# Scheduling of the early gate products on the tensor engine around the attention loop of both layers

A Trainium2 kernel in raw Bass, reviewed for correctness before it was run.

## The reference

~~~python
import jax
import jax.numpy as jnp
from jax import lax
import numpy as np
D_MODEL = 1024
BATCH = 1
SEQ = 256
DEPTH = 2
CTX_LEN = 256
GRID_W = 64
EPS = 1e-6
MLA_HEADS = 4
MLA_Q_RANK = 256
MLA_KV_RANK = 128
MLA_NOPE = 64
MLA_ROPE = 32
MLA_V = 64
ROPE_BASE = 10000.0
Q_BLOCK = 128
NA_HEADS = 4
NA_DIM = 64
NA_KR = 8
NA_KC = 16
ML_HEADS = 4
ML_QK = 64
ML_V = 128
ML_CHUNK = 128
N_EXPERTS = 16
D_EXPERT = 1024
EC_FACTOR = 2
MLA_W = MLA_HEADS * MLA_V
NA_W = NA_HEADS * NA_DIM
ML_W = ML_HEADS * ML_V
IN_SIZES = (MLA_Q_RANK, MLA_KV_RANK, MLA_ROPE,
            NA_W, NA_W, NA_W,
            ML_HEADS * ML_QK, ML_HEADS * ML_QK, ML_W, ML_W, 4 * ML_HEADS,
            3 * D_MODEL)
D_IN = sum(IN_SIZES)
kernel_name = 'hybrid_mla_natten_mlstm_ecmoe_diffusion'
def rmsnorm(x, g):
    xf = x.astype(jnp.float32)
    xf = xf * lax.rsqrt(jnp.mean(jnp.square(xf), axis=-1, keepdims=True) + EPS)
    return (xf * g.astype(jnp.float32)).astype(x.dtype)
def split_in(z):
    offs = np.cumsum(IN_SIZES)[:-1].tolist()
    return jnp.split(z, offs, axis=-1)
def rope_2d(n):
    t = jnp.arange(n)
    pos = jnp.stack([t // GRID_W, t % GRID_W], axis=-1).astype(jnp.float32)
    nf = MLA_ROPE // 4
    inv = ROPE_BASE ** (-jnp.arange(nf, dtype=jnp.float32) / nf)
    ang = pos[..., None] * inv
    return jnp.cos(ang), jnp.sin(ang)
def apply_rope_2d(x, cos, sin):
    xs = x.reshape(x.shape[:-1] + (2, 2, MLA_ROPE // 4))
    x1, x2 = xs[..., 0, :], xs[..., 1, :]
    cos, sin = cos.astype(x.dtype), sin.astype(x.dtype)
    out = jnp.stack([x1 * cos - x2 * sin, x1 * sin + x2 * cos], axis=-2)
    return out.reshape(x.shape)
def mla_queries(cq, g_q, w_uq, cos, sin):
    q = jnp.einsum('bnr,rhe->bnhe', rmsnorm(cq, g_q), w_uq)
    q_nope, q_rope = q[..., :MLA_NOPE], q[..., MLA_NOPE:]
    if cos is not None:
        q_rope = apply_rope_2d(q_rope, cos[:, None], sin[:, None])
    return jnp.concatenate([q_nope, q_rope], axis=-1)
def mla_keys_values(ckv, kr, g_kv, w_ukv, cos, sin):
    kv = jnp.einsum('bnr,rhe->bnhe', rmsnorm(ckv, g_kv), w_ukv)
    k_nope, v = kv[..., :MLA_NOPE], kv[..., MLA_NOPE:]
    if cos is not None:
        kr = apply_rope_2d(kr, cos, sin)
    k_rope = jnp.broadcast_to(kr[:, :, None, :], k_nope.shape[:3] + (MLA_ROPE,))
    return jnp.concatenate([k_nope, k_rope], axis=-1), v
def block_attention(q, k, v):
    B, n, H, E = q.shape
    scale = E ** -0.5
    qb = jnp.moveaxis(q.reshape(B, n // Q_BLOCK, Q_BLOCK, H, E), 1, 0)
    def one_block(q_blk):
        s = jnp.einsum('bqhe,bkhe->bhqk', q_blk, k).astype(jnp.float32) * scale
        p = jax.nn.softmax(s, axis=-1).astype(v.dtype)
        return jnp.einsum('bhqk,bkhv->bqhv', p, v)
    o = lax.map(one_block, qb)
    return jnp.moveaxis(o, 0, 1).reshape(B, n, H, v.shape[-1])
def neighbourhood_attention(q, k, v, k_ctx, v_ctx, rpb):
    B, n, H, d = q.shape
    rows = n // GRID_W
    kr = min(NA_KR, rows)
    scale = d ** -0.5
    grid = lambda t: t.reshape(B, rows, GRID_W, H, d)
    qg, kg, vg = grid(q), grid(k), grid(v)
    cols = jnp.arange(GRID_W)
    col_idx = jnp.clip(cols - NA_KC // 2, 0, GRID_W - NA_KC)[:, None] + jnp.arange(NA_KC)[None, :]
    dc = col_idx - cols[:, None]
    n_loc = kr * NA_KC
    def one_row(r):
        rs = jnp.clip(r - kr // 2, 0, rows - kr)
        q_r = lax.dynamic_index_in_dim(qg, r, axis=1, keepdims=False)
        k_win = lax.dynamic_slice_in_dim(kg, rs, kr, axis=1)[:, :, col_idx]
        v_win = lax.dynamic_slice_in_dim(vg, rs, kr, axis=1)[:, :, col_idx]
        dr = rs + jnp.arange(kr) - r
        bias = rpb[:, dr[:, None, None] + NA_KR - 1, dc[None] + NA_KC - 1]
        bias = jnp.transpose(bias, (0, 2, 1, 3)).reshape(H, GRID_W, n_loc).astype(jnp.float32)
        s_loc = jnp.einsum('bwhd,biwjhd->bhwij', q_r, k_win).reshape(B, H, GRID_W, n_loc)
        s_ctx = jnp.einsum('bwhd,bchd->bhwc', q_r, k_ctx)
        s = jnp.concatenate([s_loc.astype(jnp.float32) * scale + bias,
                             s_ctx.astype(jnp.float32) * scale], axis=-1)
        p = jax.nn.softmax(s, axis=-1).astype(v.dtype)
        p_loc = p[..., :n_loc].reshape(B, H, GRID_W, kr, NA_KC)
        return (jnp.einsum('bhwij,biwjhd->bwhd', p_loc, v_win)
                + jnp.einsum('bhwc,bchd->bwhd', p[..., n_loc:], v_ctx))
    o = lax.map(one_row, jnp.arange(rows))
    return jnp.moveaxis(o, 0, 1).reshape(B, n, H, d)
def mlstm_scan(q, k, v, i_pre, f_pre, state, with_out):
    B, H, n, _ = q.shape
    nc = n // ML_CHUNK
    chunks = lambda t: jnp.moveaxis(t.reshape((B, H, nc, ML_CHUNK) + t.shape[3:]), 2, 0)
    tri = jnp.tril(jnp.ones((ML_CHUNK, ML_CHUNK), dtype=bool))
    def step(carry, inp):
        C, nv, m = carry
        qc, kc, vc, ic, fc = inp
        b = jnp.cumsum(jax.nn.log_sigmoid(fc), axis=-1)
        bL = b[..., -1]
        w_log = bL[..., None] - b + ic
        m_new = jnp.maximum(bL + m, jnp.max(w_log, axis=-1))
        decay = jnp.exp(bL + m - m_new)
        w = jnp.exp(w_log - m_new[..., None])
        C_new = decay[..., None, None] * C + jnp.einsum('bhs,bhsv,bhsk->bhvk', w, vc, kc)
        n_new = decay[..., None] * nv + jnp.einsum('bhs,bhsk->bhk', w, kc)
        new = (C_new, n_new, m_new)
        if not with_out:
            return new, None
        d_log = jnp.where(tri, b[..., :, None] - b[..., None, :] + ic[..., None, :], -jnp.inf)
        inter = b + m[..., None]
        m_t = jnp.maximum(inter, jnp.max(d_log, axis=-1))
        a = jnp.exp(inter - m_t)
        s = jnp.einsum('bhtk,bhsk->bhts', qc, kc) * jnp.exp(d_log - m_t[..., None])
        num = a[..., None] * jnp.einsum('bhvk,bhtk->bhtv', C, qc) + jnp.einsum('bhts,bhsv->bhtv', s, vc)
        den = a * jnp.einsum('bhk,bhtk->bht', nv, qc) + jnp.sum(s, axis=-1)
        h = num / jnp.maximum(jnp.abs(den), jnp.exp(-m_t))[..., None]
        return new, h
    state, hs = lax.scan(step, state, (chunks(q), chunks(k), chunks(v), chunks(i_pre), chunks(f_pre)))
    if not with_out:
        return state, None
    return state, jnp.moveaxis(hs, 0, 2).reshape(B, H, n, ML_V)
def mlstm_bidir(mq, mk, mv, mg, mq_c, mk_c, mv_c, mg_c, b_ml, ctx_out):
    def prep(q, k, v, g):
        B, n, _ = q.shape
        th = lambda t, dd: jnp.transpose(t.reshape(B, n, ML_HEADS, dd), (0, 2, 1, 3)).astype(jnp.float32)
        gates = jnp.transpose((g + b_ml).astype(jnp.float32).reshape(B, n, 4, ML_HEADS), (2, 0, 3, 1))
        return th(q, ML_QK), th(k, ML_QK) * (ML_QK ** -0.5), th(v, ML_V), gates
    q, k, v, g = prep(mq, mk, mv, mg)
    qc, kc, vc, gc = prep(mq_c, mk_c, mv_c, mg_c)
    B = q.shape[0]
    zero = (jnp.zeros((B, ML_HEADS, ML_V, ML_QK), jnp.float32),
            jnp.zeros((B, ML_HEADS, ML_QK), jnp.float32),
            jnp.zeros((B, ML_HEADS), jnp.float32))
    fl = lambda t: jnp.flip(t, axis=2)
    s_f, hc_f = mlstm_scan(qc, kc, vc, gc[0], gc[1], zero, ctx_out)
    _, h_f = mlstm_scan(q, k, v, g[0], g[1], s_f, True)
    s_b, hc_b = mlstm_scan(fl(qc), fl(kc), fl(vc), fl(gc[2]), fl(gc[3]), zero, ctx_out)
    _, h_b = mlstm_scan(fl(q), fl(k), fl(v), fl(g[2]), fl(g[3]), s_b, True)
    h = jnp.transpose(h_f + fl(h_b), (0, 2, 1, 3))
    if not ctx_out:
        return h, None
    return h, jnp.transpose(hc_f + fl(hc_b), (0, 2, 1, 3))
def mlstm_output(h, o, g_ml):
    hn = rmsnorm(h, g_ml.reshape(ML_HEADS, ML_V)).reshape(o.shape[:2] + (ML_W,))
    return hn.astype(o.dtype) * jax.nn.sigmoid(o)
def merge(a, b, m, gates, w_br_mla, w_br_na, w_br_ml, w_out):
    g_a, g_b, g_m = jnp.split(jax.nn.sigmoid(gates), 3, axis=-1)
    flat = lambda t: t.reshape(t.shape[:2] + (-1,))
    y = g_a * (flat(a) @ w_br_mla) + g_b * (flat(b) @ w_br_na) + g_m * (m @ w_br_ml)
    return y @ w_out
def token_mixers(h, hc, w_in, g_q, g_kv, w_uq, w_ukv, rpb, b_ml, g_ml,
                 w_br_mla, w_br_na, w_br_ml, w_out, ctx_out):
    n = h.shape[1]
    (cq, ckv, kr, nq, nk, nv, mq, mk, mv, mo, mg, bg) = split_in(h @ w_in)
    (cq_c, ckv_c, kr_c, nq_c, nk_c, nv_c, mq_c, mk_c, mv_c, mo_c, mg_c, bg_c) = split_in(hc @ w_in)
    cos, sin = rope_2d(n)
    k_c, v_c = mla_keys_values(ckv_c, kr_c, g_kv, w_ukv, None, None)
    k_l, v_l = mla_keys_values(ckv, kr, g_kv, w_ukv, cos, sin)
    a = block_attention(mla_queries(cq, g_q, w_uq, cos, sin),
                        jnp.concatenate([k_c, k_l], axis=1), jnp.concatenate([v_c, v_l], axis=1))
    nh = lambda t: t.reshape(t.shape[:2] + (NA_HEADS, NA_DIM))
    b = neighbourhood_attention(nh(nq), nh(nk), nh(nv), nh(nk_c), nh(nv_c), rpb)
    m, m_c = mlstm_bidir(mq, mk, mv, mg, mq_c, mk_c, mv_c, mg_c, b_ml, ctx_out)
    y = merge(a, b, mlstm_output(m, mo, g_ml), bg, w_br_mla, w_br_na, w_br_ml, w_out)
    if not ctx_out:
        return y, None
    a_c = block_attention(mla_queries(cq_c, g_q, w_uq, None, None), k_c, v_c)
    b_c = block_attention(nh(nq_c), nh(nk_c), nh(nv_c))
    y_c = merge(a_c, b_c, mlstm_output(m_c, mo_c, g_ml), bg_c, w_br_mla, w_br_na, w_br_ml, w_out)
    return y, y_c
def expert_choice_ffn(h, w_router, w1, w3, w2):
    B, n, _ = h.shape
    cap = EC_FACTOR * n // N_EXPERTS
    aff = jax.nn.softmax((h @ w_router).astype(jnp.float32), axis=-1)
    g, idx = lax.top_k(jnp.swapaxes(aff, 1, 2), cap)
    bidx = jnp.arange(B)[:, None, None]
    xs = h[bidx, idx]
    hid = jax.nn.silu(jnp.einsum('becd,edf->becf', xs, w1)) * jnp.einsum('becd,edf->becf', xs, w3)
    y = jnp.einsum('becf,efd->becd', hid, w2) * g[..., None].astype(h.dtype)
    return jnp.zeros_like(h).at[bidx, idx].add(y)
def setup_inputs(seed: int = 0) -> dict:
    key = jax.random.key(seed)
    ks = iter(jax.random.split(key, 32))
    nrm = lambda shape, scale: jax.random.normal(next(ks), shape, jnp.float32) * scale
    L, D = DEPTH, D_MODEL
    f_bias = jnp.linspace(3.0, 6.0, ML_HEADS)
    gate_base = jnp.concatenate([jnp.zeros(ML_HEADS), f_bias, jnp.zeros(ML_HEADS), f_bias])
    return {
        'x': nrm((BATCH, SEQ, D), 1.0),
        'c': nrm((BATCH, D), 1.0),
        'ctx': nrm((BATCH, CTX_LEN, D), 1.0),
        'c_ctx': nrm((D,), 1.0),
        'w_mod': nrm((L, D, 6 * D), 0.5 * D ** -0.5),
        'b_mod': nrm((L, 6 * D), 0.02),
        'g_pre1': 1.0 + nrm((L, D), 0.02),
        'g_post1': 1.0 + nrm((L, D), 0.02),
        'g_pre2': 1.0 + nrm((L, D), 0.02),
        'g_post2': 1.0 + nrm((L, D), 0.02),
        'w_in': nrm((L, D, D_IN), D ** -0.5),
        'g_q': 1.0 + nrm((L, MLA_Q_RANK), 0.02),
        'g_kv': 1.0 + nrm((L, MLA_KV_RANK), 0.02),
        'w_uq': nrm((L, MLA_Q_RANK, MLA_HEADS, MLA_NOPE + MLA_ROPE), MLA_Q_RANK ** -0.5),
        'w_ukv': nrm((L, MLA_KV_RANK, MLA_HEADS, MLA_NOPE + MLA_V), MLA_KV_RANK ** -0.5),
        'rpb': nrm((L, NA_HEADS, 2 * NA_KR - 1, 2 * NA_KC - 1), 0.1),
        'b_ml_gates': gate_base + nrm((L, 4 * ML_HEADS), 0.1),
        'g_ml': 1.0 + nrm((L, ML_W), 0.02),
        'w_br_mla': nrm((L, MLA_W, D), MLA_W ** -0.5),
        'w_br_na': nrm((L, NA_W, D), NA_W ** -0.5),
        'w_br_ml': nrm((L, ML_W, D), ML_W ** -0.5),
        'w_out': nrm((L, D, D), D ** -0.5),
        'w_router': nrm((L, D, N_EXPERTS), D ** -0.5),
        'w_e1': nrm((L, N_EXPERTS, D, D_EXPERT), D ** -0.5),
        'w_e3': nrm((L, N_EXPERTS, D, D_EXPERT), D ** -0.5),
        'w_e2': nrm((L, N_EXPERTS, D_EXPERT, D), D_EXPERT ** -0.5),
    }
def reference(x, c, ctx, c_ctx, w_mod, b_mod, g_pre1, g_post1, g_pre2, g_post2, w_in, g_q, g_kv,
              w_uq, w_ukv, rpb, b_ml_gates, g_ml, w_br_mla, w_br_na, w_br_ml, w_out,
              w_router, w_e1, w_e3, w_e2):
    xc = ctx
    for l in range(DEPTH):
        ctx_out = l < DEPTH - 1
        mod = jax.nn.silu(c) @ w_mod[l] + b_mod[l]
        mod_c = jax.nn.silu(c_ctx) @ w_mod[l] + b_mod[l]
        sh1, sc1, gt1, sh2, sc2, gt2 = jnp.split(mod[:, None, :], 6, axis=-1)
        shc1, scc1, gtc1, shc2, scc2, gtc2 = jnp.split(mod_c, 6, axis=-1)
        h = rmsnorm(x, g_pre1[l]) * (1.0 + sc1) + sh1
        hc = rmsnorm(xc, g_pre1[l]) * (1.0 + scc1) + shc1
        y, y_c = token_mixers(h, hc, w_in[l], g_q[l], g_kv[l], w_uq[l], w_ukv[l], rpb[l],
                              b_ml_gates[l], g_ml[l], w_br_mla[l], w_br_na[l], w_br_ml[l],
                              w_out[l], ctx_out)
        x = x + gt1 * rmsnorm(y, g_post1[l])
        h2 = rmsnorm(x, g_pre2[l]) * (1.0 + sc2) + sh2
        x = x + gt2 * rmsnorm(expert_choice_ffn(h2, w_router[l], w_e1[l], w_e3[l], w_e2[l]), g_post2[l])
        if ctx_out:
            xc = xc + gtc1 * rmsnorm(y_c, g_post1[l])
            hc2 = rmsnorm(xc, g_pre2[l]) * (1.0 + scc2) + shc2
            xc = xc + gtc2 * rmsnorm(expert_choice_ffn(hc2, w_router[l], w_e1[l], w_e3[l], w_e2[l]), g_post2[l])
    return x
_drawn_inputs = setup_inputs
def setup_inputs(seed=0):
    import zlib
    import numpy as np
    out = dict(_drawn_inputs(seed))
    spreads = {}
    factors = {'g_post2': 3.091, 'g_q': 7.716, 'g_kv': 2.715, 'rpb': 5.281}
    for name, (base, spread) in spreads.items():
        noise = np.random.default_rng([zlib.crc32(name.encode()), seed]).standard_normal(out[name].shape)
        drawn = base * np.exp(spread * noise) if base else spread * noise
        out[name] = jnp.asarray(drawn.astype(out[name].dtype))
    for name, factor in factors.items():
        out[name] = (out[name] * factor).astype(out[name].dtype)
    return out
~~~

## The kernel before

This version passed the check below.

Parts that the change does not touch are left out, as marked.

~~~python
from contextlib import ExitStack
import numpy as np
import concourse.bass as bass
from concourse import mybir
F32 = mybir.dt.float32
ALU = mybir.AluOpType
ACT = mybir.ActivationFunctionType
AX = mybir.AxisListType
P = 128
D = 1024
KD = D // P
CTX = 256
SEQ = 256
T = CTX + SEQ
EPS = 1e-6
NEG = -1e30
GRID_W = 64
HEADS = 4
Q_RANK = 256
NOPE = 64
ROPE = 32
QK = NOPE + ROPE
NA_KR, NA_KC = 8, 16
RPB_R, RPB_C = 2 * NA_KR - 1, 2 * NA_KC - 1
ML_V = 128
N_EXP = 16
CAP = 32
GROUP = P // CAP
SLOTS = 7
SLOT = 2048
BLK = SLOT // KD
C_CQ, C_CKV, C_NQ, C_NK, C_NV = 0, 256, 416, 672, 928
C_MQ, C_MK, C_MV, C_MO, C_MG, C_BG = 1184, 1440, 1696, 2208, 2720, 2736
MOD_GROUPS = [(l, g) for l in range(2) for g in range(3)]
# ... lines 35 to 69 left out
    hot_ready=16, rows_scaled=16, weighted=4, gathered=16, gt_tr=4, gt_ready=4, xs_lat=8, xs_ctx=8, silu=N_EXP,
    hid_ready=N_EXP, hid_tr=N_EXP, hidT_ready=N_EXP, y_taken=N_EXP,
    scattered=32, ya_added=25, post2_squared=4,
)
def before(name, l):
    return LAYER0[name] * l
SUMMED = [{2: 6, 3: 15}, {5: 6}]
FIRST_SUMMED = [(0, 1), (2,), (3,), (4, 5), (6, 7), (), ()]
def mods_summed(l, u):
    return [(o, u - first) for o, first in SUMMED[l].items() if first <= u < first + KD]
def weight_loads(layer):
    loads = [("mod", *MOD_GROUPS[0], k) for k in range(KD)] if layer == 0 else []
    for c, ks in zip((C_MQ, C_MK, C_MV, C_MV + BLK, C_NQ, C_NK, C_NV), FIRST_SUMMED):
        if c in (C_NQ, C_NV):
            loads.append(("max", layer, int(c == C_NV)))
        loads.append(("in", layer, c, BLK))
        if layer == 0:
            loads += [("mod", *MOD_GROUPS[1], k) for k in ks]
    loads += [("in", layer, C_CKV, C_NQ - C_CKV)]
    loads += [("in", layer, c, BLK) for c in (C_CQ, C_MO, C_MO + BLK)]
    loads += [("in", layer, C_BG + m * D, BLK) for m in range(3)]
    loads += [("branch", layer, jp) for jp in range(2)]
    for jp in range(KD // 2):
        for m in range(3):
            if jp:
                loads += [("in", layer, C_BG + m * D + jp * BLK, BLK)]
            step = 3 * jp + m
            for u in (2 * step - 1, 2 * step):
                loads += [("mod", *MOD_GROUPS[o], k) for o, k in mods_summed(layer, u)]
        if 1 <= jp < KD // 2 - 1:
            loads += [("branch", layer, jp + 1)]
    loads += [("out", layer, nb) for nb in range(D // BLK)]
    return loads
def ring_loads(layer):
    return [w for w in weight_loads(layer) if w[0] != "branch"]
PROJECTIONS = ["gate_parts", "mq0", "gate_rows", "mq1", "mk0", "mk1", *(f"mv{h}{t}" for h in range(2) for t in range(4)),
      "nq0", "nq1", "nk0", "nk1", *(f"nv{t}" for t in range(4)), "ckv", "kr_parts", "cq0", "cq1", "kr", "ckv_sum", "cq_sum",
      "mo0", "mo1", *(f"q{h}" for h in range(HEADS)), "k0", "k1", *(f"v{t}" for t in range(4)), "mo2", "mo3"]
PROJECTION_BANK, BANK_USED_BY = [], []
def _assign_banks():
    turn = 0
    for name in 2 * PROJECTIONS:
        if name[:2] in ("nq", "nk", "nv"):
            b = 7
        else:
            b = turn % 4
            turn += 1
        same = [i for i, c in enumerate(PROJECTION_BANK) if c == b]
        BANK_USED_BY.append(same[-1] if same else None)
        PROJECTION_BANK.append(b)
_assign_banks()
def pj_index(l, name):
    if l == 0 and name in ("gate_parts", "mq0"):
        return int(name == "gate_parts")
    return l * len(PROJECTIONS) + PROJECTIONS.index(name)
GROUPS = N_EXP // GROUP
EXPERT_LOADS = []
for _e in range(N_EXP + 1):
    if _e < N_EXP:
        EXPERT_LOADS += [(_e, m, q) for m in range(2) for q in range(4)]
    if _e:
        EXPERT_LOADS += [(_e - 1, 2, q) for q in range(4)]
BASE = []
_n = 0
for _l in range(2):
    BASE.append(_n)
    _n += len(ring_loads(_l)) + len(EXPERT_LOADS)
SPARE = [{14: "yg", 17: "xst1", 20: "ya0", 23: "ya1", 56: "mix0", 72: "mix1", 88: "mix2", 104: "mix3", 120: "held", 136: "mixer_consts"},
         {2: "ctx_rows", 5: "mixer_consts", 8: "old_rows", 11: "ya0", 14: "mix0", 17: "yg", 20: "mix1", 23: "mix2",
          26: "mix3", 29: "merged_end", 32: "ya1", 35: "gains", 38: "held"}]
SPARE_ORDER = [[120, 56, 72, 88, 104, 20, 136], [23, 14, 17], [2, 5, 38, 8, 11], [14, 20, 23, 26], [29, 32, 17, 35]]
SLOT_OF, PREVIOUS, USE = [], [], []
def _assign_slots():
    turn, last, count = 0, {}, {f"mix{i}": 2 for i in range(4)}
    for l in range(2):
        spare = [None] * len(ring_loads(l)) + [SPARE[l].get(j) for j in range(len(EXPERT_LOADS))]
        for name in spare:
            slot = name
            if name is None:
                slot, turn = turn % SLOTS, turn + 1
            count[slot] = count.get(slot, 0) + 1
            PREVIOUS.append(last.get(slot))
            last[slot] = len(SLOT_OF)
            SLOT_OF.append(slot)
            USE.append(count[slot])
_assign_slots()
EARLY_ORDER = ("P1", "P2", "P6", "P5", "P7", "P3", "P4")
LATE_ORDER = ("P1", "P2", "P5", "P6", "P3", "P4", "P7")
EARLY, BLOCKS = 3, 12
L_TOKENS = (T, SEQ)
def gate_block(l, n):
    return BASE[l] + ring_loads(l).index(("in", l, C_BG + n % 3 * D + n // 3 * BLK, BLK))
def order_of(n):
    return EARLY_ORDER if n < EARLY else LATE_ORDER
def product_done(l, n, name):
    return before("products", l) + 7 * n + 1 + order_of(n).index(name)
def added_before(l, n):
    return before("gate_added", l) + (3 * n if n <= EARLY else 3 * EARLY + 4 * (n - EARLY))
def product_banks(n):
    if n < EARLY:
        return ((6, 7, 7), (7, 6, 6))[n % 2]
    return n % 2, 2, 5
def early_products(l, i):
    nu = len(Layer(l).units)
    if l:
        return 4 * max(2, 7 * EARLY * i // nu)
    return max(8, 28 * EARLY * i // nu)
def ended(l, i):
    first = early_products(l, i) if i else 0
    return [divmod(p, 7) for p in range(7 * EARLY) if first <= 4 * p + 3 < early_products(l, i + 1)]
def branch_bank(u):
    return 3 + u % 2
def max_load(layer, u):
    return BASE[layer] + ring_loads(layer).index(("max", layer, u // 4))
def issue_order(l):
    order = [(w, None) for w in weight_loads(l)]
    experts = [(("expert", l, *a), j) for j, a in enumerate(EXPERT_LOADS)]
    def pick(js):
        return [experts[j] for j in js]
    ring = [e for e in experts if e[1] not in SPARE[l]]
    if l == 0:
        mods = [(("mod4", l, k), None) for k in range(KD)]
        order += mods[:4] + ring[:3] + mods[4:] + pick(SPARE_ORDER[0]) + ring[3:7] + pick(SPARE_ORDER[1]) + ring[7:]
        return order
    return order[:-4] + pick(SPARE_ORDER[2][:3]) + order[-4:] + pick(SPARE_ORDER[2][3:]) + ring[:3] + pick(SPARE_ORDER[3]) + \
        ring[3:7] + pick(SPARE_ORDER[4]) + ring[7:]
def expert_load(l, e, m, q):
    return BASE[l] + len(ring_loads(l)) + EXPERT_LOADS.index((e, m, q))
def backbone(nc, x, c, ctx, c_ctx, w_mod, b_mod, g_pre1, g_post1, g_pre2, g_post2, w_in, g_q, g_kv, w_uq, w_ukv,
             rpb, b_ml_gates, g_ml, w_br_mla, w_br_na, w_br_ml, w_out, w_router, w_e1, w_e3, w_e2, rope, out):
    with ExitStack() as stack:
        def sb(name, *shape):
            return stack.enter_context(nc.sbuf_tensor(name, [P, *shape], F32))
        sems = {}
        def sem(name):
            if name not in sems:
                sems[name] = stack.enter_context(nc.semaphore(name))
            return sems[name]
        layers = [Layer(0), Layer(1)]
        X = sb("X", 4, D)
        ring = sb("ring", SLOTS, SLOT)
        held = sb("held", SLOT)
        rows = sb("rows", 7, 512)
        mod_tmp, b_row, g_row = (rows[:, i, :] for i in (4, 5, 6))
        def gate_row(l, g):
            return rows[:, 2 - 2 * l + (g - 1 if l == 0 else 2 - g), :]
        ident = sb("ident", P)
        ones = sb("ones", P)
        mixer_consts = sb("mixer_consts", 2176)
        mask_f = mixer_consts[:, 0:512]
        mask_b = mixer_consts[:, 512:1152]
        wukv = mixer_consts[:, 1152:1664].rearrange("p (a n) -> p a n", a=2)
        rope_t = mixer_consts[:, 1664:2176].rearrange("p (a n) -> p a n", a=2)
        iota = sb("iota", CAP)
        wuq = sb("wuq", 2, HEADS, QK + ROPE)
        wrt = sb("wrt", KD, 2 * N_EXP)
        sum4 = sb("sum4", ROPE)
        sum4_turned = sb("sum4_turned", ROPE)
        mgw = sb("mgw", KD, 32)
        vrow = sb("vrow", P)
        vcol = sb("vcol", 32)
        cT = sb("cT", KD, 32)
        modT = sb("modT", 2, 3, 4, 4, 2)
        bml = sb("bml", 2)
        one_add = sb("one_add", 3)
        pick = sb("pick", 2, 32)
        eps_t = sb("eps_t", 1)
        stat = sb("stat", 64)
        top8 = sb("top8", 8)
        ARENA = 23568
        arena = sb("arena", ARENA)
        def view(at, *dims):
            n = int(np.prod(dims))
            assert at + n <= ARENA, (at, dims)
            v = arena[:, at:at + n]
            if len(dims) == 1:
                return v
            names = "abcde"[:len(dims)]
            return v.rearrange(f"p ({' '.join(names)}) -> p {' '.join(names)}",
                               **{k: d for k, d in zip(names, dims)})
        hT = view(0, KD, T)
        mT = view(4096, HEADS, T)
        gate_sum = view(21008, 2, 2, 32)
        first_acc = [view(4096, SLOT), view(6144, SLOT)]
        kr_parts = view(15888, T)
        gate_parts = view(22032, T)
        aT = {"mla": view(6144, 2, T), "na": view(7168, 2, T)}
        mq = view(8192, 2, T)
        mk = view(9216, 2, T)
        sgo = view(14352, HEADS, T)
        mv1 = view(10240, 4, HEADS, ML_V + 1)
        hml = view(12304, 4, HEADS, ML_V)
        E = [view(14352 + 2048 * b, 4, T) for b in range(2)]
        rI, rF, rA, rS, rG = (view(18448 + 512 * b, T) for b in range(5))
        rM = rA
        R3 = view(21008, 3, T)
        gcol = view(22544, 4, 64)
        enm = view(22800, 4, 64)
        xn1 = view(12304, 4, D)
        junk1 = view(19968, D)
        cq = view(10240, 2, T)
        ckv = view(11264, T)
        sq = view(21520, 3, T)
        rs2 = [view(11776, T), view(23056, T)]
        qT = view(12304, HEADS, T)
        kT = view(16400, HEADS, T)
        vM = view(22544, 4, HEADS * 64)
        krt = view(9728, 2, SEQ)
        kr_a, kr_b = (krt[64:96, b, :] for b in range(2))
        qrt = view(21520, HEADS, SEQ)
        nq = view(18448, 2, T)
        nk = view(19472, 2, T)
        nv = view(20496, 4, HEADS * 64)
        early = [view(at, T) for at in (10240, 10752, 11264, 11776, 21520, 22032)]
        BT = view(8192, HEADS, 6, GRID_W)
        Pa = [view(14352 + 512 * b, T) for b in range(2)]
        PT = [view(15376 + 512 * b, T) for b in range(2)]
# ... lines 287 to 309 left out
        GT = view(22400, 2, SEQ)
# ... lines 311 to 325 left out
        def weight_sums_of(l, n):
            if l:
                return [mT[:, :, 0:P], mT[:, :, P:2 * P], view(6144, 4, T)[:, :, 0:P]]
            places = mixer_consts[:, 1152:1664], view(9728 if n < EARLY else 23040, 512), rows[:, 4, :]
            return [v.rearrange("p (k n) -> p k n", k=4) for v in places]
        sg_m = [view(14352 + 512 * b, T) for b in range(4)]
# ... lines 332 to 334 left out
        ps = stack.enter_context(nc.psum_tensor("ps", [P, 8, 512], F32))
        COL_C, COL_GQ, COL_GKV, COL_GML = 0, 16, 20, 22
# ... lines 337 to 349 left out
        maxima = nc.dram_tensor("maxima", [2, 2 * HEADS, T], F32)
# ... lines 351 to 354 left out
        def _(sp):
# ... lines 356 to 402 left out
            for l in range(2):
                n_ring, n_expert = BASE[l], BASE[l] + len(ring_loads(l))
                for (kind, lw, *a), j in issue_order(l):
# ... lines 406 to 414 left out
                    if kind == "branch":
# ... lines 416 to 425 left out
                        continue
                    if kind == "max":
                        L, half = layers[l], a[0]
                        if half == 0:
# ... lines 430 to 455 left out
        def _(pool):
# ... lines 457 to 629 left out
            def weight_sums(l, n, which=range(4)):
# ... lines 631 to 636 left out
                for i in which:
                    o, a, b, last_read = ((t1, t2, t3, t4) if n < EARLY else (t1, t2, t4, t3))[i]
                    if n and last_read:
                        pool.wait_ge(sem("products"), product_done(l, n - 1, last_read))
# ... lines 641 to 643 left out
            def gate_sums_made(l):
                token_sums(l)
                for n in range(1, BLOCKS):
                    if n == EARLY:
                        pool.wait_ge(sem("attn_v"), before("attn_v", l) + len(layers[l].units) // 2)
                    weight_sums(l, n)
# ... lines 650 to 698 left out
        def _(pe):
# ... lines 700 to 788 left out
            for l, L in enumerate(layers):
# ... lines 790 to 966 left out
                pe.wait_ge(sem("wuqr_ready"), before("wuqr_ready", l) + 1)
                for h in range(HEADS):
                    project(l, f"q{h}", lambda b: b[:, tq], [(wuq[:, k, h, :], cq[:, k, tq]) for k in range(2)])
                for hp in range(HEADS // 2):
                    project(l, f"k{hp}", lambda b: b[:, :], [(wukv[:, 0, hp * P:(hp + 1) * P], ckv[:, :])])
                for t in range(4):
                    project(l, f"v{t}", lambda b: b[:, 0:256], [(ckv[:, t * P:(t + 1) * P], wukv[:, 1, :])])
                w = blk(next_slot())
                for j in range(2):
                    feature_major(l, f"mo{2 + j}", w, j, tq, j == 1)
                last_projection = pj[0]
                def score(i):
                    kind, h, t = L.units[i]
                    nkey = T if t >= 2 else CTX
                    if i >= 2:
                        pe.wait_ge(sem("attn_exp"), before("attn_exp", l) + (i - i % 2 if kind == "na" else i - 1))
                    p0 = 64 * (h % 2)
                    if kind == "mla":
                        a, b = qT[0:QK, h, t * P:(t + 1) * P], kT[0:QK, h, 0:nkey]
                    else:
                        a, b = nq[p0:p0 + 64, h // 2, t * P:(t + 1) * P], nk[p0:p0 + 64, h // 2, 0:nkey]
                    pe.matmul(ps[:, i % 2, 0:nkey], a, b, start=True, stop=True).then_inc(sem("attn_score"), 1)
                def turn(i):
                    kind, h, t = L.units[i]
                    nk_ = 4 if t >= 2 else 2
                    pe.wait_ge(sem("attn_p"), before("attn_p", l) + i + 1)
                    if i >= 2:
                        pe.wait_ge(sem("attn_pt"), before("attn_pt", l) + i - 1)
                    for j in range(nk_):
                        mm = transpose(ps[:, 2 + i % 2, j * P:(j + 1) * P], Pa[i % 2][:, j * P:(j + 1) * P], P)
                    mm.then_inc(sem("attn_tr"), 1)
                def values(i):
                    kind, h, t = L.units[i]
                    nk_ = 4 if t >= 2 else 2
                    v = vM if kind == "mla" else nv
                    pe.wait_ge(sem("attn_pt"), before("attn_pt", l) + i + 2)
                    if i >= 4:
                        pe.wait_ge(sem("attn_o"), before("attn_o", l) + i // 2 - 1)
                    for j in range(nk_):
                        for b in range(2):
                            mm = pe.matmul(ps[64 * b:64 * b + 64, 4 + i // 2 % 2, 0:P], v[:, j, (h + b) * 64:(h + b + 1) * 64],
                                           PT[b][:, j * P:(j + 1) * P], start=j == 0, stop=j == nk_ - 1)
                    mm.then_inc(sem("attn_v"), 1)
                def gate_matmul(n, p, k, w):
                    A11, A12, A21, A22 = token_quarters(l)
                    S1, S2, S3, S4 = token_sums_of(l)
                    B11, T3, B21, B22 = quarters(w)
                    T1, T2, T4 = weight_sums_of(l, n)
                    A, B, C = (ps[:, b, 0:L_TOKENS[l] // 2] for b in product_banks(n))
                    early_ = n < EARLY
                    name = order_of(n)[p]
                    o, wt, at = dict(P1=(A, B11, A11), P2=(B, B21, A12), P6=(A, T2, S2), P5=(C, T1, S1), P7=(A, T3, S3),
                                     P3=(C, B22, S4), P4=(A if early_ else B, T4, A22))[name]
                    if k == 0:
                        sums, tokens = before("weight_sums", l) + 4 * n, before("token_sums", l)
                        copied, added = before("part_copied", l) + 4 * n, added_before(l, n)
                        if name == "P1":
                            if 0 < n < EARLY:
                                pe.wait_ge(sem("gate_added"), added)
                            elif n >= EARLY + 2:
                                pe.wait_ge(sem("gate_added"), added_before(l, n - 1))
                        elif name == "P2":
                            if n and n != EARLY:
                                pe.wait_ge(sem("part_copied"), copied)
                        elif name == "P6":
                            pe.wait_ge(sem("token_sums"), tokens + 2)
                            pe.wait_ge(sem("weight_sums"), sums + 2)
                            pe.wait_ge(sem("part_copied"), copied + 1)
                        elif name == "P5":
                            pe.wait_ge(sem("weight_sums"), sums + 1)
                            if early_:
                                pe.wait_ge(sem("gate_added"), added + 1)
                            elif n > EARLY:
                                pe.wait_ge(sem("gate_added"), added - 2)
                        elif name == "P7":
                            pe.wait_ge(sem("token_sums"), tokens + 3)
                            pe.wait_ge(sem("weight_sums"), sums + (3 if early_ else 4))
                            pe.wait_ge(sem("part_copied"), copied + (2 if early_ else 3))
                        elif name == "P3":
                            pe.wait_ge(sem("token_sums"), tokens + 4)
                            pe.wait_ge(sem("part_copied"), copied + (3 if early_ else 2))
                        else:
                            pe.wait_ge(sem("weight_sums"), sums + (4 if early_ else 3))
                            pe.wait_ge(sem("gate_added"), added + (2 if early_ else 1))
                    first = ("P1", "P2", "P5") if early_ else ("P1", "P2", "P5", "P4")
                    mm = pe.matmul(o, wt[:, k, :], at[:, k, :], start=name in first and k == 0, stop=k == 3,
                                   skip_group_check=True)
                    if k == 3:
                        mm.then_inc(sem("products"), 1)
                    return mm
                def gate_products(n0, n1):
                    for i in range(n0, n1):
                        n, p, k = i // 28, i % 28 // 4, i % 4
                        if i % 28 == 0:
                            gate_w[0] = next_slot()
                        mm = gate_matmul(n, p, k, gate_w[0])
                        if i % 28 == 0:
                            mm.then_inc(used, 1)
                gate_w = [None]
                slot_done[0] = False
                nu = len(L.units)
                for i in range(nu + 2):
                    if i == 0:
                        if l == 0:
                            pe.wait_ge(sem("mod_row"), 2)
                        gate_products(0, 8)
                        pe.wait_ge(sem("proj_taken"), last_projection)
                        pe.wait_ge(sem("roped"), before("roped", l) + 1)
                    if i < nu:
                        if i < nu // 2:
                            score(i)
                        elif i % 2 == 0:
                            score(i)
                            score(i + 1)
                        gate_products(early_products(l, i), early_products(l, i + 1))
                    if 1 <= i <= nu:
                        turn(i - 1)
                    if i >= 3 and i % 2:
                        values(i - 3)
                pe.wait_ge(sem("attn_o"), before("attn_o", l) + nu // 2)
                pe.wait_ge(sem("proj_taken"), pj[0])
                pe.nop().then_inc(used, 1)
                def branch_product(u, wb):
                    jp, m, half = u // 6, u // 2 % 3, u % 2
                    cols = slice(half * P, (half + 1) * P)
                    k0, src = ((0, aT["mla"]), (2, aT["na"]), (4, mT))[m]
                    nk_ = 4 if m == 2 else 2
                    freed = 0
                    if u >= 2:
                        pe.wait_ge(sem("mg_used"), before("mg_used", l) + u - 1)
                    for k in range(nk_):
                        if k == nk_ - 2 and half:
                            freed = (1 if jp else 0) + mods_done(l, u)
                        mm = pe.matmul(ps[:, branch_bank(u), tq], wb[:, k0 + k, cols], src[:, k, tq],
                                       start=k == 0, stop=k == nk_ - 1)
                        if freed and k == nk_ - 2:
                            mm.then_inc(used, freed)
                    mm.then_inc(sem("mg_branch"), 1)
                    merge_mods(l, u)
                def seven_products(n, u, w, wb):
                    assert taken[0] - 1 == gate_block(l, n)
                    for p in range(7):
                        for k in range(4):
                            gate_matmul(n, p, k, w)
                        if LATE_ORDER[p] == "P3":
                            branch_product(u, wb)
                    branch_product(u + 1, wb)
                for jp in range(KD // 2):
                    wb = branches[jp % 2]
                    pe.wait_ge(sem(f"branch_landed_{jp % 2}"), 48 * (2 * l + jp // 2 + 1))
                    for m in range(3):
                        u = 6 * jp + 2 * m
                        if jp:
                            seven_products(u // 2, u, next_slot(), wb)
                        else:
                            branch_product(u, wb)
                            branch_product(u + 1, wb)
                def spread_gate(which):
                    row = gate_row(l, which)
                    for si, s in enumerate(L.streams):
                        for half in range(2):
                            g = si * 2 + half
                            if which == 1 and g >= 2:
                                pe.wait_ge(sem("g1_taken"), before("g1_taken", l) + g - 1)
                            r = 32 * ((2 if which == 2 else 0) + half) + s
                            pe.matmul(ps[:, gate_bank(which, g), :], ident[:, r:r + 1].to_broadcast([P, P]), row,
                                      start=True, stop=True).then_inc(sem(f"g{which}_ready"), 1)
                pe.wait_ge(sem("merged"), before("merged", l) + KD)
                wo = [blk(next_slot()) for nb in range(D // BLK)]
                o = 0
                for t in L.chunks:
                    for nb in range(D // BLK):
                        if t == L.chunks[-1] and nb == 2:
                            pe.wait_ge(sem("router_scaled"), l + 1)
                            pe.wait_ge(sem("g1_taken"), before("g1_taken", l) + 2 * L.ns)
                            for si, s in enumerate(L.streams):
                                mm = pe.matmul(ps[:, 6, si * P:(si + 1) * P], ones[:, :], wsh[:, s, :, :].rearrange("p k e -> p (k e)"),
                                               start=True, stop=True)
                            mm.then_inc(sem("shift_ready"), 1)
                        if o >= 6:
                            pe.wait_ge(sem("wo_taken"), before("wo_taken", l) + o - 5)
                        for k in range(KD):
                            mm = pe.matmul(ps[:, o % 6, 0:BLK], merged[:, k, t * P:(t + 1) * P], wo[nb][:, k, :],
                                           start=k == 0, stop=k == KD - 1)
                            if k == 0 and t == L.chunks[-1] and nb:
                                mm.then_inc(used, 1)
                        mm.then_inc(sem("wo_ready"), 1)
                        o += 1
                    if t == L.chunks[0]:
                        if l == 0:
                            mod_turn(3)
                        pe.wait_ge(sem("mod_col"), 6 if l else 4)
                        spread_gate(1)
                pe.wait_ge(sem("wo_ready"), before("wo_ready", l) + o)
                pe.nop().then_inc(used, 1)
                def turn_rows(j):
                    t, b = L.chunks[j], turned_bank(L, j)
                    if j == L.nt - 1:
                        pe.wait_ge(sem("x_half"), l + 1)
                    else:
                        pe.wait_ge(sem("x_post1"), before("x_post1", l) + j + 1)
                    if j == 1:
                        pe.wait_ge(sem("shift_taken"), l + 1)
                    else:
                        pe.wait_ge(sem("wo_taken"), before("wo_taken", l) + (4 if L.nt == 2 else (12, 0, 14, 16)[j]))
                    if j == 3:
                        pe.wait_ge(sem("xt_act"), before("xt_act", l) + 1)
                        pe.wait_ge(sem("xt_dve"), before("xt_dve", l) + 1)
                    for k in range(KD):
                        if k == 4 and j == L.nt - 1:
                            pe.wait_ge(sem("x_post1"), before("x_post1", l) + j + 1)
# ... lines 1178 to 1213 left out
                R = N_EXP * L.ns
# ... lines 1215 to 1225 left out
                M, NT, NW = L.M, L.NT, L.NW
# ... lines 1227 to 1360 left out
        def _(act):
# ... lines 1362 to 1409 left out
            for l, L in enumerate(layers):
# ... lines 1411 to 1520 left out
                def part_copy(n, name, g0, g1):
                    if name in ("P2", "P7", "P3"):
                        return
                    A, B, C = (ps[:, b, 0:L_TOKENS[l] // 2] for b in product_banks(n))
                    dst, src = dict(P1=(g0[:, half1], A), P6=(g1[:, half1], A), P5=(g1[:, half2], C),
                                    P4=(g0[:, half2], A if n < EARLY else B))[name]
                    act.wait_ge(sem("products"), product_done(l, n, name))
                    copy(dst, src).then_inc(sem("part_copied"), 1)
                nu = len(L.units)
                for i in range(nu + 1):
                    if i < nu:
                        n_ = T if L.units[i][2] >= 2 else CTX
                        act.wait_ge(sem("attn_max"), before("attn_max", l) + i + 1)
                        if i >= 2:
                            act.wait_ge(sem("attn_tr"), before("attn_tr", l) + i - 1)
                        act.activation(Pa[i % 2][:, 0:n_], ps[:, i % 2, 0:n_], ACT.Exp, bias=stat[:, 32 + i % 2:33 + i % 2],
                                       accum_out=stat[:, 34 + i % 2:35 + i % 2]).then_inc(sem("attn_exp"), 1)
                    if i < nu:
                        for n, p in ended(l, i):
                            part_copy(n, EARLY_ORDER[p], early[2 * n], early[2 * n + 1])
                    if i >= 1:
                        pt_copy(i - 1)
                act.wait_ge(sem("attn_o"), before("attn_o", l) + nu // 2)
                act.wait_ge(sem("gate_added"), before("gate_added", l) + 3 * EARLY)
                act.wait_ge(sem("part_copied"), before("part_copied", l) + 4 * EARLY)
                for u in range(24):
                    n, s0, s1 = u // 2, sg_m[u % 4], sg_m[(u + 1) % 4]
                    if n < EARLY:
                        if u >= 4:
                            act.wait_ge(sem("mg_used"), before("mg_used", l) + u - 2)
# ... lines 1551 to 1615 left out
                NW = L.NW
# ... lines 1617 to 1692 left out
        def _(dve):
# ... lines 1694 to 1754 left out
            for l, L in enumerate(layers):
# ... lines 1756 to 1774 left out
                dve.scalar_tensor_tensor(out=rA[fg, :], in0=rF[fg, :], scalar=-1.0, in1=rF[fg, :],
                                         op0=ALU.mult, op1=ALU.max).then_inc(sem("abs_f"), 1)
                dve.wait_ge(sem("log1p"), before("log1p", l) + 1)
                own(dve.scalar_tensor_tensor(out=rS[fg, :], in0=rF[fg, :], scalar=0.0, in1=rA[fg, :],
# ... lines 1779 to 1783 left out
                own(dve.tensor_tensor_scan(out=rM[0:64, :], data0=rG[0:64, :], data1=rG[0:64, :], initial=0.0,
                                           op0=ALU.max, op1=ALU.max))
                for d in range(2):
                    rows = slice(32 * d, 32 * d + 32)
# ... lines 1788 to 1830 left out
                def head_out(u):
                    h, d = L.pairs[u]
                    r = 32 * d + h
                    for pi in range(nt // 2):
# ... lines 1835 to 1840 left out
                        own(dve.scalar_tensor_tensor(out=z, in0=den, scalar=-1.0, in1=enm[:, ta:ta + 2, r:r + 1],
                                                     op0=ALU.mult, op1=ALU.max))
                        own(dve.scalar_tensor_tensor(out=z, in0=den, scalar=1.0, in1=z, op0=ALU.mult, op1=ALU.max))
                        own(dve.reciprocal(z, z))
                        for ti in range(2):
# ... lines 1846 to 1908 left out
                def row_max(i):
# ... lines 1910 to 1912 left out
                    if kind == "na" and t >= 2:
# ... lines 1914 to 1916 left out
                        own(dve.tensor_tensor(loc, loc, BT[:, h, d0:d0 + 4, :].rearrange("p d c -> p (d c)"), ALU.add))
                    dve.tensor_reduce(stat[:, 32 + i % 2:33 + i % 2], ps[:, i % 2, 0:n_], AX.X, ALU.max, negate=True)\
                        .then_inc(sem("attn_max"), 1)
                def normalise(i):
# ... lines 1921 to 1933 left out
                def gate_add(n, quarter, g0, g1):
                    A, B, C = (ps[:, b, 0:L_TOKENS[l] // 2] for b in product_banks(n))
                    early_ = n < EARLY
                    last, src, dst, copied = dict(C11=("P2", B, g0[:, half1], 1), C12=("P3", C, g1[:, half1], 2 if early_ else 3),
                                                  C22=("P7", A, g1[:, half2], 3), C21=("P7", A, g0[:, half2], 4))[quarter]
                    dve.wait_ge(sem("products"), product_done(l, n, last))
                    dve.wait_ge(sem("part_copied"), before("part_copied", l) + 4 * n + copied)
                    dve.tensor_tensor(dst, src, dst, ALU.add).then_inc(sem("gate_added"), 1)
                nu = len(L.units)
                for i in range(nu + 3):
                    if 1 <= i <= nu:
                        normalise(i - 1)
                    if i < nu // 2:
                        row_max(i)
                    elif i < nu and i % 2 == 0:
                        row_max(i)
                        row_max(i + 1)
                    if i < nu:
                        for n, p in ended(l, i):
                            quarter = dict(P2="C11", P7="C22", P3="C12")
# ... lines 1954 to 2037 left out
                R = N_EXP * ns
# ... lines 2039 to 2060 left out
                def per_token(at):
                    return stat[:, at:at + 2 * ns].rearrange("p (a e) -> p a e", e=1).to_broadcast([P, 2 * ns, N_EXP])
                own(dve.tensor_reduce(stat[:, 52:52 + 2 * ns], lgs, AX.X, ALU.max, negate=True))
                dve.tensor_tensor(lgs, lgs, per_token(52), ALU.add).then_inc(sem("lg_shift"), 1)
                dve.wait_ge(sem("lg_exp"), before("lg_exp", l) + 1)
# ... lines 2066 to 2072 left out
                for r in range(CAP // 8):
                    own(dve.max(top8[0:R, :], wk[r % 2][0:R, :]))
                    own(dve.match_replace(wk[(r + 1) % 2][0:R, :], top8[0:R, :], wk[r % 2][0:R, :], -1.0))
                own(dve.tensor_scalar(msk[0:R, :], wk[0][0:R, :], 0.0, None, ALU.is_lt))
# ... lines 2077 to 2096 left out
                NW, NB_ = L.NW, 4 * ns
# ... lines 2098 to 2202 left out
_INS = ['x', 'c', 'ctx', 'c_ctx', 'w_mod', 'b_mod', 'g_pre1', 'g_post1', 'g_pre2', 'g_post2', 'w_in', 'g_q', 'g_kv',
        'w_uq', 'w_ukv', 'rpb', 'b_ml_gates', 'g_ml', 'w_br_mla', 'w_br_na', 'w_br_ml', 'w_out',
        'w_router', 'w_e1', 'w_e3', 'w_e2']
def kernel(**inputs):
# ... lines 2207 to 2212 left out
    for name in _INS:
        a = _np.ascontiguousarray(inputs[name])
        arrays[f"in_{name}_dram"] = a
        args.append(nc.dram_tensor(f"in_{name}_dram", a.shape, _mybir.dt.from_np(a.dtype), kind="ExternalInput").ap())
    a = rope_table()
    arrays["rope_dram"] = a
    args.append(nc.dram_tensor("rope_dram", a.shape, _mybir.dt.from_np(a.dtype), kind="ExternalInput").ap())
    args.append(nc.dram_tensor("out_0_dram", (1, SEQ, D), _mybir.dt.from_np(_np.dtype("float32")), kind="ExternalOutput").ap())
# ... lines 2221 to 2224 left out
~~~

## The change

The gate blocks are computed as seven products of four matmuls each, and the first three blocks are interleaved with the attention units so that TensorE stays busy. The change starts more of that work before the first attention score: 14 matmuls in layer 0 and 16 in layer 1 as the new base of `early_products`, where both layers had 8. The remaining matmuls up to 84 are spread evenly over the units. The opening call takes its count from `early_products`, so the waits for projections and rope are covered by useful matmuls.

~~~diff
--- before.py
+++ after.py
@@ -171,10 +171,10 @@
     return n % 2, 2, 5
 def early_products(l, i):
     nu = len(Layer(l).units)
     if l:
-        return 4 * max(2, 7 * EARLY * i // nu)
-    return max(8, 28 * EARLY * i // nu)
+        return 4 * (4 + (7 * EARLY - 4) * i // nu)
+    return 14 + (28 * EARLY - 14) * i // nu
 def ended(l, i):
     first = early_products(l, i) if i else 0
     return [divmod(p, 7) for p in range(7 * EARLY) if first <= 4 * p + 3 < early_products(l, i + 1)]
 def branch_bank(u):
@@ -1068,9 +1068,9 @@
                 for i in range(nu + 2):
                     if i == 0:
                         if l == 0:
                             pe.wait_ge(sem("mod_row"), 2)
-                        gate_products(0, 8)
+                        gate_products(0, early_products(0, 0))
                         pe.wait_ge(sem("proj_taken"), last_projection)
                         pe.wait_ge(sem("roped"), before("roped", l) + 1)
                     if i < nu:
                         if i < nu // 2:
~~~

## The check

The check is the build for the chip, then a run in the instruction-level simulator with its race detector on. The run must end, and the outputs must be finite and agree with the reference within bounds. The ways it can end:

A. it passes
B. a data race: two accesses to the same memory (SBUF, PSUM or DRAM) that nothing orders, a PSUM bank conflict among them
C. a semaphore race: a wait that different increments can meet, or an increment or clear that is not ordered with a wait and can change what the wait sees
D. deadlock or hang: instructions wait on each other for ever, whether the build finds the cycle, the simulator stops, or the run times out
E. NaN or inf turns up in an output or on the way
F. wrong values: finite, but they differ from the reference by more than the check allows
G. a read of memory that was never written or still holds another tile's data, or an access out of bounds
H. the build refuses the kernel: no space, an operand or instruction that the hardware rules do not allow, or a check of the builder such as low-precision accumulation
I. the chip stops the program with an error

## The review, before the run

**Order of the opening matmuls (least trusted).** In layer 0, `gate_products(0, early_products(0, 0))` is now `gate_products(0, 14)`. With `n, p, k = i // 28, i % 28 // 4, i % 4` and `EARLY_ORDER = ("P1", "P2", "P6", "P5", ...)`, this covers P1 (0-3), P2 (4-7), P6 (8-11) and k = 0, 1 of P5 (12-13). The old count of 8 stopped exactly after P2. At n = 0, neither P1 nor P2 has a wait.

P6 at k = 0 does wait: `pe.wait_ge(sem("part_copied"), copied + 1)`, where `copied` is 0, so it needs 1. The wait is necessary. `product_banks(0)` is (6, 7, 7), and P6 accumulates into bank 6, where P1's sum still has to be copied out.

Only `part_copy` on ScalarE increments that semaphore. Its first early call is in the attention loop at i = 0, in program order behind `act.wait_ge(sem("attn_max"), before("attn_max", l) + i + 1)` and the Exp. `attn_max` comes from `row_max(0)` on VectorE, which reduces `ps[:, 0, 0:n_]`. The bank is filled by `score(0)`. The wait inside `row_max` is not shown, but it has to follow `attn_score`, because the earlier version passed the race detector.

`score(0)` is issued by TensorE after the opening call. The cycle is therefore:
- PE stands at P6 waiting for `part_copied` >= 1.
- ACT stands before the copy waiting for `attn_max` >= 1.
- DVE stands in `row_max(0)` waiting for the score.
- The score is behind P6 in PE's own stream.

`products` has reached 2, so P1's sum is ready to copy, but ACT cannot reach the copy. No other visible code raises `part_copied` in layer 0 before this. The old schedule reached P6 only inside the loop, after a score had been issued.

**Second edge of the same kind.** P5 at k = 0 is matmul 12, also inside the opening call. It waits for `gate_added` >= `added + 1`. The C11 addition is made by DVE after `row_max(0)`, so this wait closes the same cycle even if P6 were freed.

**Layer 1 count.** The opening call passes layer 0 literally, so it issues matmuls 0-13 in layer 1 too. The loop then resumes at `early_products(1, 0)` = 16. Matmuls 14 and 15 (P5, k = 2 and 3) are never issued. The k = 3 matmul carries `then_inc(sem("products"), 1)`, so P5 would lack half its sum and `products` would stay one short for every later wait. Layer 0 stops first, so this is not the first failure. Passing `l` would cure this gap but not the cycle, because 16 still includes P6 and P5.

**Checked and found safe.**
- Both formulas reach 84 at i = nu, so the three early blocks end where they did.
- `ended` starts from 0 at i = 0 and uses the new boundaries afterwards. ACT and DVE therefore list every early product once.
- `next_slot()` is still taken at each i % 28 == 0. The gap at 14-15 skips no slot.
- P6's other waits, `token_sums` >= 2 and `weight_sums` >= 2, depend on Pool. For n = 0, `weight_sums` has no wait on `products` (`if n and last_read`).
- P1, P2 and P5 start their groups and P6 accumulates, as before. No address, shape, dtype or bank assignment changes.

**Other failure kinds.** Nothing new runs before the stall. All waits remain in place, so TensorE stops instead of overwriting bank 6. That leaves little room for an earlier race, NaN or wrong value. It matches the Trainium skill's hang-debugging page, which names an unsatisfiable set of semaphore waits as a cause of kernel-level hangs.

Chances: A 2%, B 1%, C 1%, D 94%, E 0.5%, F 1%, G 0.2%, H 0.2%, I 0.1%.

Forecast: D.

## The result

The version deadlocked.

~~~text
DeadlockException: Deadlock detected!
simulate(): machine quiescent with 31 timeline(s) still parked — deadlock:
  core 0 I-10377: parked on SemWait { wait: SyncWait { sync_type: semaphore, id: 112, ant_name: Some("attn_score"), wait_mode: sem_ge_imm, wait_value: Some(1), wait_reg: None }, receive_overhead_ns: 7 }
  core 0 I-10379: parked on DeviceAcquire { device: Engine { engine: DVE, component: WAIT_STAGE }, role: OTHER, parts: DeviceParts { mask: 65535, mode: 0 } }
  core 0 I-122: parked on SemWait { wait: SyncWait { sync_type: semaphore, id: 112, ant_name: Some("attn_score"), wait_mode: sem_ge_imm, wait_value: Some(17), wait_reg: None }, receive_overhead_ns: 0 }
  core 0 I-1261: parked on SemWait { wait: SyncWait { sync_type: semaphore, id: 164, ant_name: Some("products"), wait_mode: sem_ge_imm, wait_value: Some(4), wait_reg: None }, receive_overhead_ns: 35 }
  core 0 I-1263: parked on DeviceAcquire { device: Engine { engine: Pool, component: WAIT_STAGE }, role: OTHER, parts: DeviceParts { mask: 65535, mode: 0 } }
  core 0 I-2334: parked on DeviceAcquire { device: Engine { engine: PE, component: WAIT_STAGE }, role: OTHER, parts: DeviceParts { mask: 65535, mode: 0 } }
  core 0 I-2334: parked on SemWait { wait: SyncWait { sync_type: semaphore, id: 190, ant_name: Some("part_copied"), wait_mode: sem_ge_imm, wait_value: Some(1), wait_reg: None }, receive_overhead_ns: 29 }
  core 0 I-2335: parked on DeviceAcquire { device: Engine { engine: PE, component: WAIT_STAGE }, role: OTHER, parts: DeviceParts { mask: 65535, mode: 0 } }
  core 0 I-2336: parked on DeviceAcquire { device: Engine { engine: PE, component: WAIT_STAGE }, role: OTHER, parts: DeviceParts { mask: 65535, mode: 0 } }
  core 0 I-2337: parked on DeviceAcquire { device: Engine { engine: PE, component: WAIT_STAGE }, role: OTHER, parts: DeviceParts { mask: 65535, mode: 0 } }
  core 0 I-2339: parked on DeviceAcquire { device: Engine { engine: PE, component: WAIT_STAGE }, role: OTHER, parts: DeviceParts { mask: 65535, mode: 0 } }
  core 0 I-8660: parked on DeviceAcquire { device: Engine { engine: Activation, component: WAIT_STAGE }, role: OTHER, parts: DeviceParts { mask: 65535, mode: 0 } }
  core 0 I-8660: parked on SemWait { wait: SyncWait { sync_type: semaphore, id: 239, ant_name: Some("attn_max"), wait_mode: sem_ge_imm, wait_value: Some(1), wait_reg: None }, receive_overhead_ns: 8 }
  core 0 I-8662: parked on DeviceAcquire { device: Engine { engine: Activation, component: WAIT_STAGE }, role: OTHER, parts: DeviceParts { mask: 65535, mode: 0 } }
[cut]
~~~

## The repair

A later version passed the same check. Against the failing version:

~~~diff
--- before.py
+++ after.py
@@ -165,21 +165,23 @@
     return before("products", l) + 7 * n + 1 + order_of(n).index(name)
 def added_before(l, n):
     return before("gate_added", l) + (3 * n if n <= EARLY else 3 * EARLY + 4 * (n - EARLY))
 def product_banks(n):
     if n < EARLY:
         return ((6, 7, 7), (7, 6, 6))[n % 2]
     return n % 2, 2, 5
 def early_products(l, i):
     nu = len(Layer(l).units)
+    if i == 0:
+        return 8
     if l:
-        return 4 * (4 + (7 * EARLY - 4) * i // nu)
-    return 14 + (28 * EARLY - 14) * i // nu
+        return 4 * (3 + (7 * EARLY - 3) * i // nu)
+    return 10 + (28 * EARLY - 10) * i // nu
 def ended(l, i):
     first = early_products(l, i) if i else 0
     return [divmod(p, 7) for p in range(7 * EARLY) if first <= 4 * p + 3 < early_products(l, i + 1)]
 def branch_bank(u):
     return 3 + u % 2
 def max_load(layer, u):
     return BASE[layer] + ring_loads(layer).index(("max", layer, u // 4))
 def issue_order(l):
     order = [(w, None) for w in weight_loads(l)]
@@ -1063,19 +1065,19 @@
                         if i % 28 == 0:
                             mm.then_inc(used, 1)
                 gate_w = [None]
                 slot_done[0] = False
                 nu = len(L.units)
                 for i in range(nu + 2):
                     if i == 0:
                         if l == 0:
                             pe.wait_ge(sem("mod_row"), 2)
-                        gate_products(0, early_products(0, 0))
+                        gate_products(0, 8)
                         pe.wait_ge(sem("proj_taken"), last_projection)
                         pe.wait_ge(sem("roped"), before("roped", l) + 1)
                     if i < nu:
                         if i < nu // 2:
                             score(i)
                         elif i % 2 == 0:
                             score(i)
                             score(i + 1)
                         gate_products(early_products(l, i), early_products(l, i + 1))
~~~

## Which parts matter

Each of these was run through the same check:

- only the part of the repair at lines 174 to 176 (from `if l:`) of the failing version: passed the check
- only the part of the repair at lines 1072 to 1072 (from `gate_products(0, early_products(0, 0))`) of the failing version: failed with a data race ("RaceCondition: Single-core race (core 0) / READ(held) without proper synchronization with prior op WRITE(held) which is Pool instruction #88, but this READ is only synchronized with Pool instructions through #65. / Prior Instruction I-1240 :  PL TensorTensor wait:S[n1_ctx]>=8 out=[dt.float32@held_set:[[2048, 128], [1, 1024]]] in=[dt.float32@arena_set+256:[[23568, 128], [512, 4], [1, 256]], dt.float32@arena_set+2304:[[23568, 128], [512, 4], [1, 256]]] op=AluOpType.add  update:S[token_sums]++1")

## Why

**Cause.** Two changed lines move work across a synchronisation point. `return 14 + (28 * EARLY - 14) * i // nu` gives 14 at i = 0 in layer 0. `gate_products(0, early_products(0, 0))` issues those 14 matmuls before the loop's first `score(i)`. By `n, p, k = i // 28, i % 28 // 4, i % 4` they are P1 (0-3), P2 (4-7), P6 (8-11) and half of P5 (12-13). The old 8 ended exactly after P2, the last product of block 0 that has no wait in `gate_matmul` on ScalarE or VectorE.

**Code order on each engine, layer 0, trip 0.**
- TensorE: P1, P2, then P6, whose k = 0 has `pe.wait_ge(sem("part_copied"), copied + 1)`, that is 1. `score(0)`, which raises `attn_score`, comes later.
- VectorE: `row_max(0)`, which raises `attn_max`, and only then the additions of `ended(0, 0)`.
- ScalarE: the wait for `attn_max` of 1, the Exp, and only then `part_copy`, which raises `part_copied`.

So TensorE waits for ScalarE, ScalarE for VectorE, and VectorE for a score that stands behind P6. The tool prints these three waits: I-2334 for `part_copied` 1, I-8660 for `attn_max` 1, I-10377 for `attn_score` 1.

The wait of I-1261 for `products` 4 follows from the stall. For block 0, `product_done` gives 4 only to P5. The numbering puts I-1261 beside Pool's I-1263, so it fits `weight_sums` of block 1. Pool would then have finished its sums for block 0, and P6's other waits would be met. P5's wait for `gate_added` of 1 would close a second cycle through `row_max(0)`; TensorE never got that far.

**What removes it.** The part at lines 174 to 176 passed alone. Its `if i == 0: return 8` makes `early_products(0, 0)` equal 8, so the unchanged opening call stops after P2, and the loop in both layers resumes at 8. P6 and P5 now follow `score(0)`. This cures the cycle: every wait is still there, and those of P6 and P5 now stand behind the score that their increments need. The early start beyond 8 matmuls is given up.

The part at line 1072 adds nothing to that, since both spellings then give 8. Alone it failed with a data race. There, in layer 0, the opening call issues 0-7 and the loop resumes at 14, so 8-13 are never issued. All waits sit under `if k == 0`, so the waits of P6 and P5 vanish with matmuls 8 and 12, while P5's k = 2 and 3 still run.

The reported write goes to `held` and raises `token_sums`. It adds the two halves of k of `hT` over tokens 256 to 511, which fits S1, the operand of P5. The text names neither the reading instruction nor the place of S1, so that match is an inference.

**Not settled.** Inside the passing part, the new bases 10 and 3 were not run apart from `if i == 0: return 8`. Without that line, and with the opening call of the failing version, a base of 10 would still put P6's k = 0 (matmul 8) before the score, so the cycle should return (not run). With that line and the old bases 14 and 4, the printed code shows no cycle, so the one added condition may be the smallest repair (not run).

Layer 1 of the failing version would have issued 0-13 and resumed at 16, losing the end of P5. No run reached it.

## On a chip

The chip would hang as well: the waits are in the program itself, and each engine's increment stands behind its own unmet wait. The Trainium skill's TensorE page says that only weight loads are pulled ahead and that matmuls stay in program order, so `score(0)` could not overtake P6. No chip run is shown.

## The review in hindsight

The forecast was right, letter and cause. The step that decided it was turning 14 into product names with `i % 28 // 4`, finding P6 at matmul 8, and then following `part_copied` back to the only incrementer in the printed code. That `part_copy` stands behind the `attn_max` wait in ScalarE's stream. The tool printed the same three waits.

The hidden wait in `row_max` was inferred from the earlier pass of the race detector, and I-10377, which waits for `attn_score` 1 and is numbered beside DVE's I-10379, bears it out.

The remark on layer 1 also holds as arithmetic: an opening call with a literal layer and a loop that resumes elsewhere leave matmuls unissued. The run of line 1072 alone shows what such a gap can do in layer 0, where it failed as a race, most likely because the skipped matmuls carried the waits. No real flaw in the review stands out.

## What to carry to other kernels

When work is moved earlier in one engine's stream, list every wait it carries and follow each to the increment that meets it. If that increment depends on something the same engine issues later, the move deadlocks. A bare number such as 8 may mark the last piece of work that needs no other engine, so translate counts into named pieces before changing them. Where two calls split one range, check that the first ends where the second begins: a gap can drop the waits that later pieces rely on, as line 1072 alone did in the run that failed with a race.
